# A change to a kernel

A Trainium2 kernel in raw Bass. Each change is traced through the code before it is run; then its result is given, and at the end why.

## The inputs

From the reference program:

~~~python
D_MODEL = 1024
BATCH = 1
SEQ = 256
DEPTH = 1
GROUP_HEADS = 4
HEAD_DIM = 64
GROUP_WIDTH = GROUP_HEADS * HEAD_DIM
N_GROUPS = 4
D_MIX = N_GROUPS * GROUP_WIDTH
IN_SIZES = (GROUP_WIDTH, GROUP_WIDTH, GROUP_WIDTH, GROUP_WIDTH, GROUP_HEADS, GROUP_HEADS, GROUP_WIDTH, GROUP_WIDTH, GROUP_WIDTH, GROUP_WIDTH, GROUP_WIDTH, GROUP_WIDTH, GROUP_WIDTH, GROUP_WIDTH, GROUP_WIDTH, GROUP_WIDTH)
N_IN = sum(IN_SIZES)
MLSTM_F_OFFSET = 4 * GROUP_WIDTH + GROUP_HEADS
MLSTM_CHUNK = 64
HGRN_CHUNK = 64
SCONV_WIDTH = 3
MOBA_BLOCK = 256
MOBA_TOPK = 3
MOBA_QCHUNK = 32
REL_BUCKETS = 32
REL_MAX_DIST = 128
N_MEM = 256
CROSS_HEADS = 4
CROSS_HEAD_DIM = 128
CROSS_WIDTH = CROSS_HEADS * CROSS_HEAD_DIM
D_FF = 2816
FFN_CONV_WIDTH = 3
RMS_EPS = 1e-6
NEG_BIG = -1e30
FOX_HEADS = 8
NSA_HEADS = 8
NSA_GROUPS = 2
NSA_HPG = NSA_HEADS // NSA_GROUPS
BRANCH_WIDTH = 512
N_BRANCH = 2
N_NSA_BRANCH = 3
ROPE_DIM = HEAD_DIM // 4
ROPE_THETA = 500000.0
Q_BLOCK = 128
CMP_LEN = 32
def setup_inputs(seed=0):
    out = dict(first_inputs(seed))
    for name, value in second_inputs(seed + 1).items():
        if name != "x":
            out[name + "_2"] = value
    return out
def setup_inputs(seed=0):
    import zlib
    import numpy as np
    out = dict(_drawn_inputs(seed))
    spreads = {}
    factors = {'mlstm_norm': 3.443,
     'hgrn_norm': 3.324,
     'ffn_conv_b': 8.0,
     'norm_mix_2': 8.0,
     'fox_f_bias_2': 64.0,
     'nsa_cmp_pos_2': 8.0,
     'norm_ffn_2': 8.0,
     'peer_u_2': 2.932,
     'norm_final_2': 8.122}
    for name, (base, spread) in spreads.items():
        noise = np.random.default_rng([zlib.crc32(name.encode()), seed]).standard_normal(out[name].shape)
        drawn = base * np.exp(spread * noise) if base else spread * noise
        out[name] = jnp.asarray(drawn.astype(out[name].dtype))
    for name, factor in factors.items():
        out[name] = (out[name] * factor).astype(out[name].dtype)
    return out
~~~

## The kernel

This version passes the check below. Parts that the changes do not touch are left out, as marked.

~~~python
from contextlib import ExitStack
import numpy as np
import concourse.bass as bass
from concourse import mybir
P = 128
T = 256
NT = T // P
DM = 1024
KC = DM // P
PC = 1024
NR = 4
NB = 4
HD = 64
# ... lines 14 to 28 left out
GW = 256
# ... lines 30 to 107 left out
def jobs():
    out = []
    n = {}
    def job(name, sem):
        n[sem] = n.get(sem, 0) + 1
        out.append((name, sem, n[sem]))
# ... lines 114 to 225 left out
JOBS = jobs()
JOB = {name: n for n, (name, _, _) in enumerate(JOBS)}
def build(nc, a):
    with ExitStack() as ctx:
        sems = {}
        def S(name):
            if name not in sems:
                sems[name] = ctx.enter_context(nc.semaphore(name))
            return sems[name]
        BASE = -(-nc.sbuf_base // 32) * 32
        def sb(name, at, n, dt=F32):
# ... lines 237 to 241 left out
        at = 176 + wide
# ... lines 243 to 245 left out
        halves = sb("halves", at + NR * PC, 2 * NR * PC, F32R).rearrange("p (s r n) -> p s r n", s=2, r=NR)
        hi, lo = halves[:, 0], halves[:, 1]
# ... lines 248 to 258 left out
        acc = ctx.enter_context(nc.psum_tensor("acc", [P, NT, 2, 512], F32))[:]
        accf = acc.rearrange("p t n c -> p t (n c)")
# ... lines 261 to 278 left out
        x = pl.take(NT * DM).rearrange("p (t d) -> p t d", t=NT)
        const = pl.take(NCONST - 256)
        xn = pl.take(NT * DM).rearrange("p (t d) -> p t d", t=NT)
        tmp = pl.take(DM)
        gain = pl.take(DM)
        att = pl.take(3 * 1024)
        attS, attP, attT = (att[:, k * 1024:(k + 1) * 1024].rearrange("p (b n) -> p b n", b=2) for k in range(3))
        squared = att[:, 0:DM]
        root_rows = tmp[:, 0:T].rearrange("p (t n) -> p t n", t=NT)
        root_T = tmp[:, T:2 * T]
# ... lines 289 to 299 left out
        r1 = pl.take(4 * NT * GW).rearrange("p (k t n) -> p k t n", k=4, t=NT)
        RR = {"hi": r1[:, 0], "av": r1[:, 1], "mo": r1[:, 2], "hg": r1[:, 3]}
        rows1 = pl.take(7 * GW)
# ... lines 303 to 307 left out
        ya = pl.take(NT * GW).rearrange("p (t n) -> p t n", t=NT)
# ... lines 309 to 311 left out
        hmo = pl.take(2 * NT * GW)
        hm, ho = (hmo[:, k * NT * GW:(k + 1) * NT * GW].rearrange("p (t n) -> p t n", t=NT) for k in range(2))
# ... lines 314 to 318 left out
        memr = area[:, pl.at - NT * DM:pl.at].rearrange("p (t d) -> p t d", t=NT)
        pad = pl.take(2 * 258).rearrange("p (k t) -> p k t", k=2)
        oc = hgD
        relv = gain[:, 0:512]
# ... lines 323 to 351 left out
        mg = pl.take(NT * 2 * DM).rearrange("p (t b n) -> p t b n", t=NT, b=2)
# ... lines 353 to 367 left out
        turned_routes = acc[:, 0, 1, 0:3 * P].rearrange("p (k t) -> p k t", k=3)
# ... lines 369 to 379 left out
        xkeep = nc.dram_tensor("xkeep", [P, NT * DM], F32).ap()
        ahead = nc.dram_tensor("ahead", [AHEAD, P, T], F32).ap()
        ss, rms_x, rms, rstd = small[:, 0:4], small[:, 4:6], small[:, 6:8], small[:, 8:10]
# ... lines 383 to 400 left out
            def link(ins, name=chain):
                counts[name] = counts.get(name, 0) + 1
                ins.then_inc(S(name), 1)
                eng.wait_ge(S(name), counts[name])
# ... lines 405 to 408 left out
        def _(sp):
            sp.dma_start(x[:, 0, :], a["x"][0, 0:P]).then_inc(S("ld_x0"), 16)
            sp.dma_start(fixc, a["consts"][:, 0:256]).then_inc(S("ld_const"), 16)
            def load(q, b):
                sp.dma_start(raw[:, b, :], a["wstream"][q]).then_inc(S(f"raw{b}"), 16)
# ... lines 414 to 419 stand in the diff
                    for b in range(NR):
                        sp.wait_ge(S("lo_ready"), NR * i + b + 1)
                        load(NR * i + NR + b, b)
            for q in range(NR + max(rounds, 0) * NR, npiece):
                sp.wait_ge(S("lo_ready"), q - NR + 1)
                load(q, q % NR)
            sp.wait_ge(S("ex_coef"), AHEAD + 2)
            sp.dma_start(x.rearrange("p t d -> p (t d)"), xkeep).then_inc(S("x_back"), 16)
# ... lines 428 to 434 stand in the diff
        def _(pe):
            mm = nc.tensor.matmul
            def bank(name):
                n = JOB[name]
                if n >= NB:
                    _, sem, value = JOBS[n - NB]
                    pe.wait_ge(S(sem), value)
# ... lines 442 to 462 left out
            def norm_T(k):
                banks = [(acc[:, j // 2, j % 2, :] if k else bank(("xn", k, j))).rearrange("p (i t) -> p i t", i=2)
                         for j in range(4)]
                for t in range(NT):
                    for c in range(KC):
                        if c % 4 == 0:
                            pe.wait_ge(S("xn_ready"), 2 * (NT * k + t) + 1 + c // 4)
                        ins = nc.tensor.transpose(banks[c // 2][:, c % 2, t * P:(t + 1) * P], xn[:, t, c * P:(c + 1) * P],
                                                  ident)
                        if t and c % 2:
                            if k:
                                ins.then_inc(S("opened"), 1)
                            else:
                                done(ins, ("xn", k, c // 2))
            def tile_T(k, t):
                for h in range(2):
                    b = bank(("xn", k, t, h))
                    pe.wait_ge(S("x_half"), 4 * (k - 2) + 2 * t + h + 1)
                    for i in range(4):
                        c = 4 * h + i
                        ins = nc.tensor.transpose(b[:, i * P:(i + 1) * P], x[:, t, c * P:(c + 1) * P], ident)
                    done(ins, ("xn", k, t, h))
            def proj_unscaled(key, k, X=X2):
                banks = [acc[:, 0, j, 0:T] for j in range(2)]
                pe.wait_ge(S("xnh_ready"), 8 + 2 * (k - 1))
                for j in range(2):
                    q, r = piece(key, j)
                    for c in range(KC):
                        if j == 0:
                            pe.wait_ge(S("xh_chunk"), 8 * (k - 2) + c + 1)
                        wh, wl = part(r, lambda z: z[:, c * P:(c + 1) * P])
                        ins = mm(banks[j], wh, X[0][:, c, :], start=c == 0, stop=False)
                        if c == 0 and j == 0 and q > 0:
                            ins.then_inc(S("piece_free"), 1)
# ... lines 497 to 507 left out
            def root_row(k):
                pe.wait_ge(S("root_rows"), k - 2)
                pe.wait_ge(S("acc_free"), NT * ((0, 0, 0, 2, 3, 6)[k]))
                for t in range(NT):
                    ins = nc.tensor.transpose(acc[:, 1, 0, t * P:(t + 1) * P], root_rows[:, t, :], ident)
                ins.then_inc(S("root_turned"), 1)
            def proj_fresh(name, key, k):
                b = (bank(name) if k else acc[:, 0, 0, :]).rearrange("p (k t) -> p k t", k=2)
# ... lines 516 to 547 left out
            def proj_R(name, key):
                b = bank(name).rearrange("p (t n) -> p t n", t=2)
                (q0, r0), (q1, r1_) = piece(key, 0), piece(key, 1)
                for t in range(NT):
                    tok = slice(t * P, (t + 1) * P)
# ... lines 553 to 559 left out
            def proj_acc(use, keys, src, need=None, hooks={}):
                pieces = [(key, k) for key in keys for k in range(2)]
                last = len(pieces) - 1
                def products(c, q, r, t, free):
                    for n in range(2):
                        tok = slice(t * P, (t + 1) * P)
                        ins = mm3(acc[:, t, n, :], (src[0][:, c, tok], src[1][:, c, tok]),
                                  part(r, lambda z: z[:, n * 512:(n + 1) * 512]), c == 0, c == last,
                                  q if free and n == 0 else 0)
                        if c == last:
                            ins.then_inc(S("acc_ready"), 1)
                single = 18 if use == 3 else 0
                groups = [[c] for c in range(single)] + [list(range(c, c + 4)) for c in range(single, last, 4)]
                for group in groups:
                    held = {}
                    for t in range(NT):
                        for c in group:
# ... lines 577 to 580 left out
                            if c == 0 and use > 1:
                                pe.wait_ge(S("acc_free"), NT * (use - 2) + t + 1)
# ... lines 583 to 585 left out
            def wide(out, key, k, done=None, free=None, tiles=range(NT)):
                q, r = piece((key[0], key[1] + k // 2), k % 2)
                for t in tiles:
                    tok = slice(t * P, (t + 1) * P)
# ... lines 590 to 595 left out
            def merge_quarter(j, k, tiles=range(NT), free=None):
                if k == 0 and j >= 2:
                    pe.wait_ge(S("merge_gated"), j - 1)
                wide(lambda t: acc[:, t, j % 2, :], ("merge", 2 * j), k,
# ... lines 600 to 605 left out
            def rows_to_T(name, src, c0, n=2):
                b = bank(name).rearrange("p (c t) -> p c t", c=2)
                for ci in range(n):
                    for t in range(NT):
                        ins = nc.tensor.transpose(b[:, ci, t * P:(t + 1) * P],
                                                  src[:, t, (c0 + ci) * P:(c0 + ci + 1) * P], ident)
                done(ins, name)
            def tile_to_T(name, src, t):
                b = bank(name)
                for c in range(4):
                    ins = nc.tensor.transpose(b[:, c * P:(c + 1) * P], src[:, t, c * P:(c + 1) * P], ident)
                done(ins, name)
            def score(u):
# ... lines 619 to 623 left out
                tok = slice(t * P, (t + 1) * P)
# ... lines 625 to 674 left out
            def attention(units, u0):
                steps = len(units) + (2 if units is ATT1 else 0)
                for i in range(steps):
                    if i < len(units):
                        score(u0 + i)
                    if units is ATT1 and i < len(MEM):
# ... lines 681 to 684 left out
                        else:
                            for k in range(2 * i - 4, 2 * i - 2):
                                wide(lambda t: acc[:, t, 0, :], ("cv", 0), k, lambda ins, t: ins.then_inc(S("cv_done"), 1))
# ... lines 688 to 732 left out
            def level(lv):
                pe.wait_ge(S("hg_x"), lv + 1)
                for t in range(NT):
                    b = bank(("hG", lv, t))
                    for h in EVEN_ODD[4]:
                        if h == 1:
                            fence(ins)
                        r = slice((h % 2) * HD, (h % 2) * HD + HD)
# ... lines 741 to 747 left out
            ML = [(0, [0, 1], slice(0, T)), (0, [2, 3], slice(0, T)), (1, [0, 1, 2, 3], slice(P, T))]
# ... lines 749 to 780 left out
            for h in EVEN_ODD[4]:
                if h == 1:
                    fence(ins)
                r = slice((h % 2) * HD, (h % 2) * HD + HD)
# ... lines 785 to 828 left out
            def mixed(t, c):
                if t == 0 and c % 2 == 0:
                    if c == 2:
                        pe.wait_ge(S("conv_split"), 1)
                    else:
                        pe.wait_ge(S("yT_ready"), 1 if c == 0 else 3)
            pe.wait_ge(S("ckv_copied"), 3)
            proj_acc(1, [("mix", i) for i in range(4)], X2, mixed, {(0, 2): block_attention_T, (1, 7): lambda: tile_T(2, 0)})
            tile_T(2, 1)
            proj_unscaled(("cq", 0), 2)
            def first_scores():
                pe.wait_ge(S("first_copied2"), 2)
                score(len(ATT1))
            proj_T(("cq", 1), ("cq", 1), X2, first_scores)
            cross_attention(len(ATT1))
            def cross_out_T():
                pe.wait_ge(S("att_out"), len(ATT1) + len(ATT2))
                tile_to_T(("coT", 1), oc, 1)
            def crossed(t, c):
                if c == 0:
                    pe.wait_ge(S("coT_ready"), t + 1)
            proj_acc(2, [("co", i) for i in range(2)], X2, crossed,
                     {(0, 2): lambda: pv(len(ATT1) + len(ATT2) - 1), (0, 3): cross_out_T, (1, 3): lambda: tile_T(3, 0)})
            tile_T(3, 1)
            proj_unscaled(("up", 0), 3)
            proj_T(("up", 1), ("up", 1))
            root_row(3)
            for f in range(2, FC):
                proj_T(("up", f), ("up", f))
            def gated(t, c):
                if t == 0:
                    pe.wait_ge(S("ffn_hidden"), c + 1)
            proj_acc(3, [("down", i) for i in range(FC // 2)], (hidh, hidl), gated, {(1, FC - 1): lambda: tile_T(4, 0)})
            tile_T(4, 1)
            T2 = [("fq", 0), ("fq", 1), ("fk", 0), ("fk", 1), ("nq", 0), ("nq", 1), ("kk",)]
            for i, key in enumerate(T2):
                if i == 0:
                    proj_unscaled(key, 4)
                else:
                    proj_T(("T2", i), key)
                if i == 0:
# ... lines 870 to 893 left out
            for j in range(2):
                for k in range(2):
                    q, r = piece(("cw1", j), k)
                    for i in range(8):
                        lp = 8 * k + i
                        rows = halves[:, :, r, i * P:(i + 1) * P]
# ... lines 900 to 904 left out
            pe.wait_ge(S("acc_free"), NT * 3)
# ... lines 906 to 949 left out
            proj_acc(4, [("branch", i) for i in range(2)], X2, branched(0),
                     {(0, 2): last_scores, (1, 0): lambda: pv(len(UNITS) - 1), (1, 2): lambda: sparse_T(0),
                      (1, 3): lambda: sparse_T(1)})
            proj_acc(5, [("branch", i) for i in range(2, 4)], (XH[:, 4:8], XL[:, 4:8]), branched(2),
                     {(1, 2): lambda: merged_T(0, 0), (1, 3): lambda: merged_T(0, 1)})
            proj_acc(6, [("wout", i) for i in range(4)], X2, merged,
                     {(0, 3): lambda: merged_T(1, 0), (1, 0): lambda: merged_T(1, 1), (1, 7): lambda: tile_T(5, 0)})
            tile_T(5, 1)
            proj_unscaled(("pq", 0), 5, (UH, UL))
            for i in range(1, 8):
                proj_T(("pq", i), ("pq", i), (UH, UL))
                if i == 1:
                    root_row(5)
            pe.wait_ge(S("first_copied5"), 2)
            pe.wait_ge(S("pq_copied"), 7)
# ... lines 965 to 972 left out
            pe.wait_ge(S("acc_free"), NT * 6)
            pe.wait_ge(S("xe_ready"), 1)
            def hidden_ahead(n, k, chunks=range(KC)):
# ... lines 976 to 979 left out
                o = acc[:, k % 2, 0, 0:T]
# ... lines 981 to 1006 left out
            for q in range(NB):
                _, sem, value = JOBS[n0 - NB + q]
                if sem != "pad_free":
                    pe.wait_ge(S(sem), value)
# ... lines 1011 to 1035 left out
            def spread(n, b, q, r, start=False, stop=False):
                pe.wait_ge(S("lo_ready"), q + 1)
                pe.wait_ge(S("ex_coef"), n + 3)
                for t in range(NT):
                    if start:
                        pe.wait_ge(S("early_gelu"), AHEAD + 1 + t)
                    tok = slice(t * P, (t + 1) * P)
                    for n_ in range(2):
                        v = part(r, lambda z: z[:, n_ * 512:(n_ + 1) * 512])
                        o = acc[:, t, n_, :]
# ... lines 1046 to 1050 left out
                        if stop:
                            ins.then_inc(S("acc_ready"), 1)
# ... lines 1053 to 1070 left out
        def _(act):
# ... lines 1072 to 1075 left out
            def root_of(src, t, out, sem="act_step"):
                at = ss[:, t:t + 1] if out is rms else ss[:, NT + t:NT + t + 1]
                link(A(squared, src, ACT.Square, accum_out=at), sem)
                link(A(out[:, t:t + 1], at, ACT.Sqrt, scale=1.0 / DM, bias=eps), "rms")
            def x_root(k, t):
                act.wait_ge(S("x_half"), 4 * (k - 2) + 2 * t + 2)
                root_of(x[:, t, :], t, rms_x)
            def acc_root(use, t):
                for n in range(2):
                    act.wait_ge(S("acc_ready"), 4 * (use - 1) + 2 * t + n + 1)
                    i = 2 * t + n
                    link(A(squared[:, 0:512], acc[:, t, n, :], ACT.Square, accum_out=sbank[:, i:i + 1]), "acc_squared")
                act.wait_ge(S("half_mean"), NT * (use - 1) + t + 1)
                link(A(rms[:, t:t + 1], sbank[:, 2 * t + 1:2 * t + 2], ACT.Sqrt, scale=1.0 / DM, bias=half_mean[:, t:t + 1]),
                     "rms")
            def first_copy(k, j, dst):
                act.wait_ge(S("first_done"), 2 * (k - 2) + j + 1)
                link(A(dst, acc[:, 0, j, 0:T], ACT.Copy), f"first_copied{k}")
# ... lines 1094 to 1097 left out
            def tile_XH(k, g, X):
                for t in range(NT):
                    for h in range(2):
                        b = got(act, ("xn", k, t, h))
                        for i in range(4):
                            c = 4 * h + i
                            ins = A(X[:, c, t * P:(t + 1) * P], b[:, i * P:(i + 1) * P], ACT.Copy, scale=C(g, c))
# ... lines 1105 to 1108 left out
            def round_piece(q, r):
# ... lines 1110 to 1112 left out
                A(hi[:, r, :], raw[:, r, :], ACT.Copy).then_inc(S("hi_ready"), 1)
# ... lines 1114 to 1121 left out
            def norm_T(k, g):
                for j in range(4):
                    if k:
                        act.wait_ge(S("opened"), j + 2)
                    b = (acc[:, j // 2, j % 2, :] if k else got(act, ("xn", k, j))).rearrange("p (i t) -> p i t", i=2)
                    for i in range(2):
                        c = 2 * j + i
                        ins = A(XH[:, c, :], b[:, i, :], ACT.Copy, scale=C(g, c))
                    link(ins, "xnh_ready")
            def turned(name, c):
                b = got(act, name).rearrange("p (c t) -> p c t", c=2)
                link(A(XH[:, c:c + 2, :], b, ACT.Copy), "xh_ready")
            def turned_tile(name, c, t):
                b = got(act, name).rearrange("p (c t) -> p c t", c=4)
                link(A(XH[:, c:c + 4, t * P:(t + 1) * P], b, ACT.Copy), "xh_ready")
            def copy_job(name, dst, sem, func=ACT.Copy):
                b = got(act, name)
                link(A(dst, b[:, 0:dst.free_size()] if dst.ndim == 2 else
                       b.rearrange("p (k t) -> p k t", k=2)[:, :, 0:dst.shape[2]], func), sem)
            def merge_copy(j):
                for t in range(NT):
                    act.wait_ge(S("merge_done"), NT * j + t + 1)
                    ins = A(mg[:, t, j // 2, (j % 2) * 512:(j % 2) * 512 + 512], acc[:, t, j % 2, :], ACT.Copy,
                            scale=rstd_x[:, t:t + 1])
# ... lines 1146 to 1153 left out
            def turned_weights(u):
# ... lines 1155 to 1160 left out
                link(A(attT[0:k, u % 2, 0:m], b[0:k, 0:m], ACT.Copy), "att_turned")
# ... lines 1162 to 1173 left out
            def attention(units, u0):
                for i in range(len(units) + 1):
# ... lines 1176 to 1183 left out
                    if units is ATT3 and i == 0:
                        link(A(cvr[0:NCMP].rearrange("p g d -> p (g d)"), got(act, ("cv2",))[0:NCMP, 0:P], ACT.Copy),
                             "cv2_done")
                    if units is ATT1:
# ... lines 1188 to 1192 left out
                        if i == 3:
                            for t in range(NT):
                                act.wait_ge(S("cv_done"), t + 1)
                                ins = A(cv[:, t, :], acc[:, t, 0, :], ACT.Copy)
# ... lines 1197 to 1212 left out
            def load_gain(k, dst):
                act.dma_start(dst, bass.AP(a["gains"].tensor, k * DM, [[0, P], [1, DM]])).then_inc(S("ld_gain"), 16)
            act.wait_ge(S("eps_ready"), 1)
            root_ready()
# ... lines 1217 to 1224 stand in the diff
            norm_T(0, "g_mix")
            link(A(gwh, cols[:, COLS["wg1"][0]:COLS["wg1"][0] + 320], ACT.Copy), "gwh_ready")
            act.wait_ge(S("ld_mem"), 16)
            for t in range(NT):
                root_of(memr[:, t, :], t, rms)
            def input_copy(i):
# ... lines 1231 to 1233 left out
                b = (got(act, ("T1", i)) if i else acc[:, 0, 0, :]).rearrange("p (k t) -> p k t", k=2)
                if name in ("mk", "ak"):
                    if i == 3:
                        act.wait_ge(S("pad_zero"), 4)
                    for h in range(4):
                        r = slice((h % 2) * HD, (h % 2) * HD + HD)
# ... lines 1240 to 1259 left out
            link(A(gi[0:4, 2, :], gi[0:4, 2, :], ACT.Exp, scale=-1.0))
# ... lines 1261 to 1265 left out
            link(A(relv[0:4, :], got(act, ("bias",))[0:4, :], ACT.Copy), "relvec_copied")
# ... lines 1267 to 1272 left out
            link(A(gi[0:4, 3, :], gi[0:4, 7, :], ACT.Exp, scale=-1.0), "ml_em")
            level_exp(1)
            input_copy(3)
            for n in range(4, 11):
# ... lines 1277 to 1280 left out
                if n == 6:
                    act.wait_ge(S("relrow_out"), 16)
                    act.dma_start(relvec, bass.AP(relrow.tensor, 0, [[512, 4], [0, P], [1, 512]])
# ... lines 1284 to 1286 left out
            for h in range(4):
                for tt, tile_, n in ((0, rel0, 128), (1, rel1, 256)):
                    act.dma_start(tile_[:, h, :], bass.AP(relvec.tensor, h * P * 512 + 255 - tt * P, [[511, P], [1, n]])
                                  ).then_inc(S("ld_rel"), 16)
            load_gain(0, gain)
# ... lines 1292 to 1312 left out
            load_gain(1, gain)
# ... lines 1314 to 1325 left out
            load_gain(2, gain)
# ... lines 1327 to 1329 left out
            for f in range(1, FC + 3):
# ... lines 1331 to 1334 left out
                if f <= FC:
# ... lines 1336 to 1339 left out
                    link(A(fa[:, g % 2, :], gpad[:, g % 2, 0:256], ACT.Identity, scale=C("fconv", g), bias=C("fb", g)), "ff_first")
# ... lines 1341 to 1344 left out
                if f >= 3:
                    g = f - 3
                    act.wait_ge(S("ff_prod"), g + 1)
                    link(A(hidh[:, g, :], ht[:, g % 2, :], ACT.Copy), "ff_hid")
# ... lines 1349 to 1356 left out
            for i in range(7):
                feed(T2[i])
                if i == 1:
# ... lines 1360 to 1363 left out
                    link(A(cb[0:8, 1, :], cb[0:8, 1, :], ACT.Exp, scale=-1.0))
                    link(A(cb[0:8, 1, :], cb[0:8, 1, :], ACT.Ln, bias=1.0), "fox_ln")
                if i == 3:
                    link(A(ng, got(act, ("ngT",))[:, 0:64].rearrange("p (t n) -> p t n", t=NT)[:, :, 8:32], ACT.Copy), "ng_ready")
# ... lines 1368 to 1372 left out
            for t in range(NT):
                link(A(fv[:, t, :], got(act, ("fv", t)), ACT.Copy, scale=rstd_x[:, t:t + 1]), "r2_copied")
            feed(("vv",))
            b = got(act, ("vv",)).rearrange("p (t n) -> p t n", t=NT)
            for t in range(NT):
                ins = A(vv[:, t, :], b[:, t, :], ACT.Copy, scale=rstd_x[:, t:t + 1])
# ... lines 1379 to 1381 left out
            link(A(crow.rearrange("p j s n -> p (j s n)"), got(act, ("crow",))[0:2 * NCMP], ACT.Copy), "crow_copied")
# ... lines 1383 to 1388 left out
            link(A(ckc[:, 0, 0:30], got(act, ("ck2",))[:, 0:30], ACT.Copy), "ck2_done")
# ... lines 1390 to 1399 left out
            def merged_T(i):
                link(A(XH[:, 4 * (i % 2):4 * (i % 2) + 4, i // 2 * P:(i // 2 + 1) * P],
                       got(act, ("mT", i)).rearrange("p (c t) -> p c t", c=4), ACT.Copy), "mTh_ready")
# ... lines 1403 to 1413 left out
            for i in range(8):
# ... lines 1415 to 1423 left out
                if i == 4:
                    act.wait_ge(S("xs_ready"), 1)
                    link(A(XH, xs, ACT.Copy), "xeh_ready")
            for t in range(NT):
                for q in range(4):
                    b = got(act, ("ps", t, q))
                    link(A(ps[:, t, 4 * q:4 * q + 4, :].rearrange("p k n -> p (k n)"), b, ACT.Copy,
                           scale=rstd_x[:, t:t + 1]), "ps_copied")
# ... lines 1432 to 1434 left out
            def activate_ahead(m, k, i):
# ... lines 1436 to 1438 left out
                A(early[:, k % 2, :], acc[:, k % 2, 0, 0:T], ACT.Gelu).then_inc(S("early_gelu"), 1)
                act.wait_ge(S("early_gelu"), n + 3)
                act.dma_start(ahead[bass.ds(n, 1)].rearrange("o p t -> (o p) t"), early[:, k % 2, :]
# ... lines 1442 to 1463 left out
            with act.Fori(0, AHEAD_TABLE // 4) as i:
                for j in range(4):
                    for q in (2 * j, 2 * j + 1):
                        g = 8 * i + q
                        act.wait_ge(S("hot_used"), g + 3)
                        A(table[:, bass.ds(4 * g, 4), :], ring[:, q % NB, :].rearrange("p (t n) -> p t n", t=4),
                          ACT.Copy).then_inc(S("tabled"), 1)
# ... lines 1471 to 1477 left out
            def gel_load(n, b):
                act.dma_start(gel[:, b, :], ahead[bass.ds(n - 2, 1)].rearrange("o p t -> (o p) t")
# ... lines 1480 to 1509 left out
            load_gain(3, gain)
# ... lines 1511 to 1517 left out
            root_ready()
            for t in range(NT):
                for h in range(2):
# ... lines 1521 to 1529 stand in the diff
            link = stepper(pool, "pool_step")
            link(G.memset(sel4, 0.0), "row_zero")
            link(G.memset(gi[:, 6, :], 0.0), "row_zero")
# ... lines 1533 to 1556 left out
            G.tensor_copy(foxh[32:40, 1, :, 1, :], decays(5)).then_inc(S("fox_rows"), 1)
        @block.vector
        def _(dve):
            link = stepper(dve, "dve_step")
# ... lines 1561 to 1570 stand in the diff
                    half = slice(h * DM // 2, (h + 1) * DM // 2)
                    ins = ts(xn[:, t, half], src[:, t, half], rstd[:, t:t + 1], None, ALU.mult)
                    ins.then_inc(S("xn_ready"), 1)
            def normed(src, root):
                for t in range(NT):
                    normed_tile(src, root, t)
            def rest_norm(k, g):
                for j in range(4):
                    if k:
                        dve.wait_ge(S("opened"), j + 2)
                    b = (acc[:, j // 2, j % 2, :] if k else got(dve, ("xn", k, j))).rearrange("p (i t) -> p i t", i=2)
                    dve.wait_ge(S("xnh_ready"), 4 * k + j + 1)
                    for i in range(2):
                        c = 2 * j + i
                        ins = stt(out=XL[:, c, :], in0=b[:, i, :], scalar=C(g, c),
                                  in1=XH[:, c, :].bitcast(F32), op0=ALU.mult, op1=ALU.subtract)
                    link(ins, "xT_ready")
            def tile_XL(k, g, X):
                for t in range(NT):
                    for h in range(2):
# ... lines 1591 to 1595 left out
                        for i in range(4):
                            c, tok = 4 * h + i, slice(t * P, (t + 1) * P)
                            ins = stt(out=X[1][:, c, tok], in0=b[:, i * P:(i + 1) * P], scalar=C(g, c),
                                      in1=X[0][:, c, tok].bitcast(F32), op0=ALU.mult, op1=ALU.subtract)
                        link(ins, "xT_ready")
            def x_inverse():
                for t in range(NT):
                    roots[0] += 1
                    dve.wait_ge(S("rms"), roots[0])
                    ins = V.reciprocal(rstd_x[:, t:t + 1], rms_x[:, t:t + 1])
# ... lines 1606 to 1608 left out
            def turned_roots(k):
                dve.wait_ge(S("root_turned"), k - 2)
                link(V.tensor_copy(root_T, acc[:, 1, 0, 0:T]), "root_copied")
            def rest_turned(name, c, sem):
# ... lines 1613 to 1615 left out
                link(tt(XL[:, c:c + 2, :], b, XH[:, c:c + 2, :].bitcast(F32), ALU.subtract), sem)
            def rest_tile(name, c, t, sem):
# ... lines 1618 to 1620 left out
                at = (slice(None), slice(c, c + 4), slice(t * P, (t + 1) * P))
                link(tt(XL[at], b, XH[at].bitcast(F32), ALU.subtract), sem)
# ... lines 1623 to 1630 left out
                q = 2 * SLOT_AT[key] + 2
                remainder(q, q % NR)
                remainder(q + 1, (q + 1) % NR)
            def joint(use, key):
# ... lines 1635 to 1646 stand in the diff
                                 op0=ALU.mult, op1=ALU.add), "x_half")
                    remainder(2 * SLOT_AT[key] + 2 + t, (2 * SLOT_AT[key] + 2 + t) % NR)
            def maxima(u):
                kind, t, heads, n = UNITS[u]
                m = len(heads)
                b = got(dve, ("score", u))[:, 0:m * n].rearrange("p (h s) -> p h s", h=m)
                if u >= 2:
                    dve.wait_ge(S("att_exp"), u - 1)
                o = attS[:, u % 2, 0:m * n].rearrange("p (h s) -> p h s", h=m)
                scale = HD ** -0.5
# ... lines 1657 to 1664 left out
                else:
                    link(stt(out=o, in0=b, scalar=scale, in1=bias, op0=ALU.mult, op1=ALU.add), "att_scaled")
                link(V.tensor_reduce(amx[:, u % 4, 0:m], o, AX.X, ALU.max, negate=True), "att_max")
            def weighted(u):
# ... lines 1669 to 1672 left out
                link(V.reciprocal(ars[:, 0:m], asum[:, u % 4, 0:m]))
# ... lines 1674 to 1681 left out
                at = slice(heads[0] * d, (heads[0] + m) * d)
# ... lines 1683 to 1703 left out
            def attention(units, u0):
                for i in range(len(units) + 2):
                    if i < len(units):
                        maxima(u0 + i)
                    if units is ATT3 and i == 0:
                        link(tt(ckc[:, 1, 0:30], got(dve, ("crot",))[:, 0:30], K("sinc"), ALU.mult), "crot_done")
                        link(tt(ckc[:, 0, 0:30], ckc[:, 0, 0:30], K("cosc"), ALU.mult))
                        for g in range(2):
                            at, c = slice(g * HD, g * HD + HD), slice(g * NCMP, (g + 1) * NCMP)
                            ins = tt(ckc[at, 2, c], ckc[at, 0, c], ckc[at, 1, c], ALU.add)
                        link(ins, "cmpk_ready")
                    if units is ATT1:
                        if i < len(MEM):
                            feed(MEM[i])
                        if i == 0:
                            head_norm(0, hm, rows1[:, 5 * GW:6 * GW], RR["mo"])
                        if i == 1:
                            head_norm(1, ho, rows1[:, 6 * GW:7 * GW], RR["hg"])
# ... lines 1722 to 1735 left out
            def head_sums(k, src):
                s8 = src.rearrange("p t (h d) -> p (t h) d", h=4)
                sq = tmp[:, 0:512].rearrange("p (k d) -> p k d", k=8)
# ... lines 1739 to 1741 left out
            def head_norm(k, src, g, gates):
                s8 = src.rearrange("p t (h d) -> p (t h) d", h=4)
                dve.wait_ge(S("hn_rt"), k + 1)
                link(V.reciprocal(hnm[k], hnr[k]))
                link(tt(s8, s8, hnm[k].unsqueeze(2).to_broadcast([P, 8, HD]), ALU.mult))
                link(tt(src, src, g.unsqueeze(1).to_broadcast([P, NT, GW]), ALU.mult))
                dve.wait_ge(S("gates_ready"), 1)
                link(tt(src, src, gates, ALU.mult), "hn_done")
# ... lines 1750 to 1758 left out
            normed(memr, rms)
# ... lines 1760 to 1780 left out
            link(V.reciprocal(lbw[:, 4:6], lbw[:, 2:4]))
# ... lines 1782 to 1824 left out
            def row_copy(i):
                name = R1[i][0]
                b = got(dve, ("R1", i)).rearrange("p (t n) -> p t n", t=2)
                bias = rows1[:, i * GW:(i + 1) * GW]
                if name == "mv":
                    for t in range(NT):
                        ins = tt(v1[:, t, :, 0:HD], b[:, t, :].rearrange("p (h d) -> p h d", h=4),
                                 bias.rearrange("p (h d) -> p h d", h=4), ALU.add)
                        link(ins, "r1_copied" if t else "dve_step")
                else:
                    link(tt(RR[name], b, bias.unsqueeze(1).to_broadcast([P, NT, GW]), ALU.add), "r1_copied")
# ... lines 1836 to 1841 left out
            dve.wait_ge(S("ld_rows1"), 16)
# ... lines 1843 to 1854 left out
            def mlstm_arg(u):
                s, heads, n = ML[u]
                b = got(dve, ("mD", u))
                for i, h in enumerate(heads):
                    ins = stt(out=EW[:, u % 2, i * n:(i + 1) * n], in0=b[:, i * n:(i + 1) * n], scalar=rc[:, 0, s, h:h + 1],
                              in1=K("maskT", 0, n), op0=ALU.add, op1=ALU.add)
                link(ins, "ml_arg")
            def mlstm_weight(u):
                dve.wait_ge(S("ml_exp"), u + 1)
                link(stt(out=WT[:, u, :], in0=got(dve, ("mQK", u)), scalar=HD ** -0.5, in1=EW[:, u % 2, :],
# ... lines 1865 to 1871 left out
            for c in range(2):
                o = yc[:, c, :]
                link(ts(o, pad[:, c, 0:256], C("sconv", c), None, ALU.mult))
                link(stt(out=o, in0=pad[:, c, 1:257], scalar=C("sconv", 2 + c), in1=o, op0=ALU.mult, op1=ALU.add))
                link(stt(out=o, in0=pad[:, c, 2:258], scalar=C("sconv", 4 + c), in1=o, op0=ALU.mult, op1=ALU.add))
            link(tt(yc, yc, TT["cb"], ALU.mult), "dve_step")
# ... lines 1878 to 2023 left out
            def roped(i):
# ... lines 2025 to 2031 left out
                else:
                    dve.wait_ge(S("key_zero"), 3)
                    for g in range(2):
                        at = slice(g * HD, g * HD + HD)
# ... lines 2036 to 2044 left out
            def gate_branch(br, t, sides=(0, 1)):
                dve.wait_ge(S("acc_ready"), 4 * (3 + br) + 2 * t + 2)
                if br == 0:
                    o = mg[:, t, 0, :]
                    link(tt(o, o, accf[:, t, :], ALU.mult), "acc_free")
                    return
                for h in sides:
                    o, s = (mg[:, t, k, h * 512:(h + 1) * 512] for k in (1, 0))
                    link(tt(o, o, acc[:, t, h, :], ALU.mult), "acc_free" if h else "dve_step")
                    link(tt(s, s, o, ALU.add), "merged")
            def rest_merged(i):
                b = got(dve, ("mT", i)).rearrange("p (c t) -> p c t", c=4)
                dve.wait_ge(S("mTh_ready"), i + 1)
                at = (slice(None), slice(4 * (i % 2), 4 * (i % 2) + 4), slice(i // 2 * P, (i // 2 + 1) * P))
# ... lines 2059 to 2081 left out
            for t in range(NT):
                for h in range(2):
                    half = slice(h * 512, (h + 1) * 512)
                    dve.wait_ge(S("acc_ready"), 4 * 5 + 2 * t + h + 1)
                    link(tt(x[:, t, half], x[:, t, half], acc[:, t, h, :], ALU.add), "x_half")
                if t == 0:
                    take(("pq", 0), 0)
            dve.nop().then_inc(S("acc_free"), NT)
# ... lines 2090 to 2112 left out
            for t in range(NT):
# ... lines 2114 to 2183 left out
                link(V.reciprocal(wrec, wsum))
# ... lines 2185 to 2188 left out
            for g0, g1 in ((0, 2), (2, T // 32)):
                with dve.Fori(g0, g1) as i:
                    for j in range(8):
                        dve.wait_ge(S("hot_used"), 8 * i + j + 1)
                        for k in range(4):
                            def at(r):
                                return rT[:, r, bass.ds(32 * i + (4 * j + k), 1)]
                            ts(hot[:, j % 2, 0, k, :], K("iota"), at(0), at(2), ALU.is_equal, ALU.mult)
                        tt(hot[:, j % 2, 1], K("iota").unsqueeze(1).to_broadcast([P, 4, NKEY]),
                           rT[:, 1, bass.ds(32 * i + 4 * j, 4)].unsqueeze(2).to_broadcast([P, 4, NKEY]), ALU.is_equal
# ... lines 2199 to 2207 left out
            def coefficients(n, b, src=None, column=None):
                g = gel[:, b, :]
                tt(g, g if src is None else src, table[:, :, bass.ds(n if column is None else column, 1)].rearrange("p t o -> p (t o)"), ALU.mult).then_inc(S("ex_step"), 1)
# ... lines 2211 to 2246 left out
            dve.wait_ge(S("ex_coef"), NKEY + 2)
            dve.wait_ge(S("x_back"), 16)
            for t in range(NT):
                for h in range(2):
# ... lines 2251 to 2265 stand in the diff
        at, w = CONST[name]
        c[:v.shape[0], at:at + w] = v.reshape(v.shape[0], w)
    p = np.arange(P)
    put("ident", np.eye(P, dtype=np.float32))
# ... lines 2270 to 2294 left out
    def rope(pos):
        ang = pos.astype(np.float32)[:, None] * inv[None, :]
        cos, sin = np.ones((P, len(pos)), np.float32), np.zeros((P, len(pos)), np.float32)
        for g in range(2):
            for half in range(2):
                at = 64 * g + 8 * half
# ... lines 2301 to 2320 left out
def layout(inp):
# ... lines 2322 to 2334 left out
    def two_chunks(w, i):
        return chunked(w[256 * i:256 * i + 256], slice(None))
# ... lines 2337 to 2384 left out
    v = f["peer_v_2"][0].reshape(NKEY, NKEY, DM).transpose(1, 0, 2)
# ... lines 2386 to 2389 left out
        at, w = COLS[name]
# ... lines 2391 to 2394 left out
    put("b1", np.concatenate([col(b[o:o + GW]) for _, o in T1], axis=1))
# ... lines 2396 to 2409 left out
    rows1 = np.concatenate([b[o:o + GW] for _, o in R1] + [f["mlstm_norm"][0], f["hgrn_norm"][0]])
    gains = np.stack([f["norm_mix_post"][0], f["norm_cross_post"][0], f["norm_ffn_post"][0], f["norm_final_2"]])
    keys = f["peer_subkeys_2"][0].transpose(3, 0, 1, 2).reshape(P, -1)
    return {"x": f["x"], "mem": f["mem"], "consts": constants(), "cols": cols, "wstream": ws,
            "rows1": rows1, "gains": gains, "keys": keys}
def kernel(**inputs):
# ... lines 2416 to 2421 left out
    a["out"] = nc.dram_tensor("out", (1, T, DM), F32, kind="ExternalOutput").ap()
    build(nc, a)
    return run_bass_kernel_spmd(nc, [arrays], core_ids=[0]).results[0]["out"]
~~~

## The check

Each version is built for the chip and then run in the instruction-level simulator with its race detector on. The run must end, and the outputs must be finite and agree with the reference within bounds. A version can fail by a data race, a semaphore race, a deadlock, NaN or inf, wrong values, a read of memory that it has not written, or a refusal by the build. The simulator fills memory that was never written with NaN and refuses most reads of bytes that still belong to an earlier tile.

## Change 1, to the kernel above

~~~diff
--- before.py
+++ after.py
@@ -414,6 +414,9 @@
             for q in range(min(NR, npiece)):
                 load(q, q)
             sp.dma_start(const, a["consts"][:, 256:NCONST]).then_inc(S("ld_masks"), 16)
+            sp.wait_ge(S("rms"), 1)
+            sp.dma_start(memr, a["mem"].rearrange("o (t p) d -> p (o t) d", p=P)).then_inc(S("ld_mem"), 16)
+            sp.dma_start(rows1, bass.AP(a["rows1"].tensor, 0, [[0, P], [1, 7 * GW]])).then_inc(S("ld_rows1"), 16)
             rounds = npiece // NR - 1
             if rounds > 0:
                 with sp.Fori(0, rounds) as i:
@@ -428,7 +431,10 @@
             for t in range(NT):
                 for h in range(2):
                     half = slice(h * 512, (h + 1) * 512)
-                    sp.wait_ge(S("out_rows"), 2 * t + h + 1)
+                    if h == 0:
+                        sp.wait_ge(S("out_rows"), t + 1)
+                    else:
+                        sp.wait_ge(S("acc_squared"), 16 + t + 1)
                     sp.dma_start(a["out"][0, t * P:(t + 1) * P, half], x[:, t, half]).then_inc(S("stored"), 16)
             sp.wait_ge(S("stored"), 32 * NT)
         @block.tensor
@@ -1217,8 +1223,6 @@
             for t in range(NT):
                 act.wait_ge(S(f"ld_x{t}"), 16)
                 root_of(x[:, t, :], t, rms_x)
-            act.dma_start(memr, a["mem"].rearrange("o (t p) d -> p (o t) d", p=P)).then_inc(S("ld_mem"), 16)
-            act.dma_start(rows1, bass.AP(a["rows1"].tensor, 0, [[0, P], [1, 7 * GW]])).then_inc(S("ld_rows1"), 16)
             for q in range(2):
                 round_piece(q, q)
             act.wait_ge(S("ld_cols"), 16)
@@ -1521,9 +1525,13 @@
                     act.wait_ge(S("x_half"), 16 + 2 * t + h + 1)
                     link(A(squared[:, 0:512], x[:, t, h * 512:(h + 1) * 512], ACT.Square,
                            accum_out=sbank[:, 2 * t + h:2 * t + h + 1]), "acc_squared")
+            for t in (0, 1):
                 act.wait_ge(S("half_mean"), 6 + t + 1)
                 link(A(rms[:, t:t + 1], sbank[:, 2 * t + 1:2 * t + 2], ACT.Sqrt, scale=1.0 / DM, bias=half_mean[:, t:t + 1]),
                      "rms")
+            for t in range(NT):
+                act.wait_ge(S("x_half"), 20 + t + 1)
+                link(A(x[:, t, 512:DM], acc[:, t, 1, :], ACT.Copy, scale=rstd[:, t:t + 1]), "acc_squared")
         @block.gpsimd
         def _(pool):
             G = nc.gpsimd
@@ -1561,10 +1569,10 @@
             V = nc.vector
             tt, ts, stt = V.tensor_tensor, V.tensor_scalar, V.scalar_tensor_tensor
             roots = [0]
-            def inverse(t, src):
+            def inverse(t, src, sem="dve_step"):
                 roots[0] += 1
                 dve.wait_ge(S("rms"), roots[0])
-                link(V.reciprocal(rstd[:, t:t + 1], src[:, t:t + 1]))
+                link(V.reciprocal(rstd[:, t:t + 1], src[:, t:t + 1]), sem)
             def normed_tile(src, root, t):
                 inverse(t, root)
                 for h in range(2):
@@ -1635,12 +1643,13 @@
                 dve.wait_ge(S("ld_gain"), 16 * use)
                 for t in range(NT):
                     at = 4 * (use - 1) + 2 * t
+                    dve.wait_ge(S("acc_ready"), at + 1)
+                    link(tt(tmp[:, 0:512], acc[:, t, 0, :], gain[:, 0:512], ALU.mult))
                     dve.wait_ge(S("acc_squared"), at + 1)
-                    link(tt(tmp[:, 0:512], acc[:, t, 0, :], gain[:, 0:512], ALU.mult))
                     link(ts(half_mean[:, t:t + 1], sbank[:, 2 * t:2 * t + 1], 1.0 / DM, EPS, ALU.mult, ALU.add), "half_mean")
-                    dve.wait_ge(S("acc_squared"), at + 2)
-                    link(tt(tmp[:, 512:DM], acc[:, t, 1, :], gain[:, 512:DM], ALU.mult), "acc_free")
-                    inverse(t, rms)
+                    dve.wait_ge(S("acc_ready"), at + 2)
+                    link(tt(tmp[:, 512:DM], acc[:, t, 1, :], gain[:, 512:DM], ALU.mult))
+                    inverse(t, rms, "acc_free")
                     for h in range(2):
                         half = slice(h * 512, (h + 1) * 512)
                         link(stt(out=x[:, t, half], in0=tmp[:, half], scalar=rstd[:, t:t + 1], in1=x[:, t, half],
@@ -2251,15 +2260,15 @@
                     half = slice(h * 512, (h + 1) * 512)
                     dve.wait_ge(S("acc_ready"), 4 * 6 + 2 * t + h + 1)
                     link(tt(x[:, t, half], x[:, t, half], acc[:, t, h, :], ALU.add), "x_half")
+            dve.wait_ge(S("ld_gain"), 64)
+            for t in range(NT):
                 dve.wait_ge(S("acc_squared"), 12 + 2 * t + 1)
                 link(ts(half_mean[:, t:t + 1], sbank[:, 2 * t:2 * t + 1], 1.0 / DM, EPS, ALU.mult, ALU.add), "half_mean")
-            dve.wait_ge(S("ld_gain"), 64)
+                link(tt(acc[:, t, 1, :], x[:, t, 512:DM], gain[:, 512:DM], ALU.mult))
             for t in range(NT):
-                inverse(t, rms)
-                for h in range(2):
-                    half = slice(h * 512, (h + 1) * 512)
-                    link(stt(out=x[:, t, half], in0=x[:, t, half], scalar=rstd[:, t:t + 1], in1=gain[:, half],
-                             op0=ALU.mult, op1=ALU.mult), "out_rows")
+                inverse(t, rms, "x_half")
+                link(stt(out=x[:, t, 0:512], in0=x[:, t, 0:512], scalar=rstd[:, t:t + 1], in1=gain[:, 0:512],
+                         op0=ALU.mult, op1=ALU.mult), "out_rows")
 def constants():
     c = np.zeros((P, NCONST), np.float32)
     def put(name, v):
~~~

### Trace

1. The hunks, in order.
- SP head: `wait_ge(S("rms"), 1)`, then the loads of `memr` (`ld_mem`) and `rows1` (`ld_rows1`).
- SP tail: half 0 waits `out_rows` t+1, half 1 waits `acc_squared` 17 or 18.
- ACT head: the same two loads removed.
- ACT tail: four squares first, then two roots, then a scaled copy from `acc[:, t, 1, :]` into `x[:, t, 512:DM]`.
- `inverse` takes a semaphore name.
- `joint`: both multiplies wait `acc_ready` in place of `acc_squared`; `acc_free` moves to the reciprocal.
- DVE tail: product x·gain for half 1 goes to `acc[:, t, 1, :]`; the reciprocals raise `x_half`; only half 0 raises `out_rows`.

2. Moved loads. Can SP block for ever on `rms` 1? The first root on ACT needs `ld_x0`, which is SP's first DMA, and `eps_ready`, which ACT already waits on. Neither depends on a later SP instruction, so SP passes. The old position followed both x roots and the new one follows the first. The extra work formerly ahead of the DMA was root 1, which reads `x[:, 1, :]` and writes `squared`, `ss` and `rms_x`. `memr` is the tail of the pool before `pad` and `rows1` is its own take, so neither lies over `x` or `att`. Each load still raises its semaphore by 16. The removed block carried no wait of its own, and ACT keeps `wait_ge(S("ld_mem"), 16)` before it reads `memr`.

3. Counts at the tail. `acc_squared` gets 4 per `acc_root` use, so 12 after three uses, then 13 to 16 from the last squares, then 17 and 18 from the copies. SP's 16+t+1 gives 17 and 18: each names the copy for its own t. `half_mean` is 6 after `joint` three times, then 7 and 8, matching ACT's 6+t+1. `x_half` is 16 after four residual updates, 20 after the last adds, then 21 and 22 from the reciprocals, matching 20+t+1. `out_rows` reaches 1 and 2, matching SP. `stored` is four times 16 = 64 = 32·NT.

4. Does the tail form a cycle? ACT squares need `x_half` 17 to 20. DVE produces all four before its first wait on `acc_squared` 13. DVE then makes `half_mean` 7 and 8, with 8 needing `acc_squared` 15, which ACT reaches without waiting on `half_mean`. ACT then runs both roots, DVE inverts, ACT copies. The order is acyclic.

5. Tail data. DVE writes the product into banks (0,1) and (1,1) after `acc_ready` up to 28, so PE has finished there. The products are fp32, so the write dtype rule holds, and each instruction has one bank of 512 columns. ACT reads bank (t,1) after `x_half` 21+t, which follows the linked product and the linked `rstd` column. ACT writes `x[:, t, 512:DM]`; DVE's read of that half is linked earlier, ACT's own squares are linked, and DVE's final `stt` touches only `x[:, t, 0:512]`. The DVE work beside the ACT copies uses SBUF only. This place is ordered.

6. `acc_free`. Could PE overwrite a bank still read by ACT? Raised on `inverse`, it follows `rms`, which follows ACT's squares of both halves, and also both linked multiplies. There is one increment per t, as before, so `NT * (use - 2) + t + 1` and `root_row`'s values still match.

7. `tmp` in `joint`. The first multiply can now start before ACT reaches its squares. Could another engine still read `root_T = tmp[:, T:2 * T]`? For use 3, `acc_ready` 9 needs PE's last down product, which waits `ffn_hidden` for the last chunk, and that chunk comes after the up results were scaled. For uses 1 and 2, `root_row(3)` has not run. Other users of `tmp` sit partly in left-out lines and are not guessed at. `gain` is read after `ld_gain` 16·use as before.

8. PSUM in `joint`, use 1, t = 0. PE raises `acc_ready` to 1 when bank (0,0) is done. ACT: `act.wait_ge(S("acc_ready"), 1)`, then `Square` reading `acc[:, 0, 0, :]`. DVE: `dve.wait_ge(S("acc_ready"), at + 1)` with at = 0, the same value, then `tt(tmp[:, 0:512], acc[:, 0, 0, :], ...)`. Is there another edge between the two reads? In the old text DVE's wait on `acc_squared` 1 put its read after ACT's. In the new text that wait comes after the multiply. ACT waits on nothing DVE raises until `half_mean`, which it needs only after both squares. So no order exists in either direction.

9. Both instructions stream 512 columns over all 128 partitions of one bank, released by one increment. The Trainium skill's page "PSUM — Partial Sum Buffer" states that two engines accessing one bank and quadrant together collide, ACT read against DVE read included, with a hardware error and wrong data; there is no arbitration. Disjoint bytes would not matter, and here the bytes are equal.

10. The second half: `acc_ready` 2 releases both DVE and ACT for bank (0,1). DVE has `acc_squared` 1 and a `half_mean` link before it, while ACT may already be streaming bank (0,1); the wait on `acc_squared` 2 that separated them is gone too. At t = 1 the values are 3 and 4, in use 3 they are 9 to 12; the same pair recurs. Since both are reads, a detector that looks only for a write in a pair would stay silent, and the values would then be right.

11. Weighing. Counts, liveness and the tail's new PSUM product close. What remains is the unordered pair of reads of one PSUM bank in `joint`, first met at use 1, t = 0, bank (0,0). It is a bank conflict on practically every schedule, since one increment releases both engines. The forecast is a race report for that bank; the doubt is whether read against read is reported.

Verdict before the run: it fails with a data race (chance of passing: 42 in 100).

### Result

The version failed with a data race.

~~~text
PsumBankConflict: PSUM bank conflict (core 0): Activation READ(acc) and the earlier DVE READ(acc) both use PSUM bank 4, partitions 0-31, and nothing orders them: the earlier instruction is DVE instruction #218 and engine Activation is only synchronized with DVE instructions through #217.
Prior Instruction I-9202 : DVE TensorTensor wait:S[acc_ready]>=1 out=[dt.float32@sb_area_59_set+7664:[[34984, 128], [1, 512]]] in=[dt.float32@acc_set:[[2048, 128], [1, 512]], dt.float32@sb_area_59_set+8688:[[34984, 128], [1, 512]]] op=AluOpType.mult  update:S[dve_step]++1
Current Instruction I-6749 : ACT Activation wait:S[acc_ready]>=1 out=[dt.float32@sb_area_59_set+9712:[[34984, 128], [1, 512]], dt.float32@sb_small_49_set+160:[[176, 128], [1, 1]]] in=[dt.float32@acc_set:[[2048, 128], [1, 512]], 0, 1, 0] func=ActivationFunctionType.Square  update:S[acc_squared]++1
~~~

## Trying a fix

Step 8 found this fault; step 10 found its second-half twin. In the message, bank 4 is `acc[:, 0, 0, :]`, I-9202 is the DVE multiply, I-6749 is the ACT `Square`, and both wait `acc_ready` 1. Waits on `acc_squared` at + 1 and at + 2 must precede the multiplies.

~~~diff
--- before.py
+++ after.py
@@ -1644,9 +1644,8 @@
                 for t in range(NT):
                     at = 4 * (use - 1) + 2 * t
-                    dve.wait_ge(S("acc_ready"), at + 1)
+                    dve.wait_ge(S("acc_squared"), at + 1)
                     link(tt(tmp[:, 0:512], acc[:, t, 0, :], gain[:, 0:512], ALU.mult))
-                    dve.wait_ge(S("acc_squared"), at + 1)
                     link(ts(half_mean[:, t:t + 1], sbank[:, 2 * t:2 * t + 1], 1.0 / DM, EPS, ALU.mult, ALU.add), "half_mean")
-                    dve.wait_ge(S("acc_ready"), at + 2)
+                    dve.wait_ge(S("acc_squared"), at + 2)
                     link(tt(tmp[:, 512:DM], acc[:, t, 1, :], gain[:, 512:DM], ALU.mult))
                     inverse(t, rms, "acc_free")
~~~

Each multiply now follows the `Square` of its own bank, and that square already follows `acc_ready`. No count moves, and ACT reaches both squares without `half_mean`, so no cycle arises. The moved `acc_free`, the loads on SP and the tail through `acc[:, t, 1, :]` stay as changed. The risk is a fault there that the first report hid, most likely through left-out lines; the printed counts and orders close. Chance of passing: 86 in 100.

The patched version passed the check.

The pass confirms that each multiply in `joint` is now ordered after the square of its bank, and that the moved loads, `acc_free` on the reciprocal and the tail pass with it; the patched version was not run on a chip. The patch cures the fault. It gives up one part of the change, the overlap of each multiply with ACT's square. No run tested the other hunks, or the second-half wait, alone.

## Why change 1 failed

The rule comes from the Trainium skill's page "PSUM — Partial Sum Buffer": ScalarE and VectorE may not be in one bank and quadrant at once, two reads included. Before the change, the waits on `acc_squared` kept DVE's multiply behind ACT's square of the same bank. That page measured error 1004 and wrong read data on trn2, so on a chip this fault can raise that error and give wrong values when the two streams overlap; this kernel was not run on a chip.

The trace in hindsight. The forecast was right. Steps 8 and 9 decided it and hold. The recount agrees: `acc_ready` 1 to 4 in use 1 and 9 to 12 in use 3, `acc_squared` 13 to 18, `x_half` 16, 20, then 22, and `stored` 64. The result settles the doubt of steps 10 and 11: read against read is reported. The second-half pair of step 10 follows from the printed waits, though no run reported it; the patched version orders it with `acc_squared` at + 2. Steps 2 and 7 leaned partly on left-out lines, for the pool layout around `memr` and for the scaling of the up results. The first report comes from `joint`, before the tail, so that run did not test the tail. The patched version keeps the tail and the moved loads as the change wrote them, and its pass bears out steps 2 to 6 on those parts.

To carry over. When a change replaces a wait on another engine's PSUM read by a wait on the matmul that feeds both, check whether ScalarE and VectorE can then be in one bank and quadrant together, even if both only read.
